# A change to a kernel

A Trainium2 kernel in Tile. Each change is traced through the code before it is run; then its result is given, and at the end why.

## The inputs

From the reference program:

~~~python
D_MODEL = 1024
BATCH = 1
SEQ = 512
DEPTH = 2
HEAD_DIM = 64
HGRN_WIDTH = D_MODEL // 4
HGRN_HEADS = HGRN_WIDTH // HEAD_DIM
HGRN_CHUNK = 64
FOURIER_WIDTH = D_MODEL // 4
FOURIER_GROUPS = FOURIER_WIDTH // HEAD_DIM
ATTN_WIDTH = D_MODEL // 2
ATTN_HEADS = ATTN_WIDTH // HEAD_DIM
MIX_WIDTH = HGRN_WIDTH + FOURIER_WIDTH + ATTN_WIDTH
DILATED_PATTERNS = ((128, 1), (512, 4), (2048, 16))
ROPE_THETA = 10000.0
D_FF = 4 * D_MODEL
RMS_EPS = 1e-6
NEG_BIG = -1e30
IN_SPLITS = (HGRN_WIDTH, HGRN_WIDTH, HGRN_WIDTH, HGRN_WIDTH, HGRN_WIDTH, FOURIER_WIDTH, ATTN_WIDTH, ATTN_WIDTH, ATTN_WIDTH)
IN_WIDTH = sum(IN_SPLITS)
SPLIT_POINTS = [sum(IN_SPLITS[:i + 1]) for i in range(len(IN_SPLITS) - 1)]
kernel_name = "hybrid_hgrn2_fnet_dilated_attn_encoder"
_drawn_inputs = setup_inputs
def setup_inputs(seed: int = 0) -> dict:
    key = jax.random.key(seed)
    ks = jax.random.split(key, 10)
    f32 = jnp.float32
    x = jax.random.normal(ks[0], (BATCH, SEQ, D_MODEL), f32)
    positions = jnp.broadcast_to(jnp.arange(SEQ, dtype=jnp.int32)[None, :], (BATCH, SEQ))
    attn_norm_w = 1.0 + 0.02 * jax.random.normal(ks[1], (DEPTH, D_MODEL), f32)
    w_in = jax.random.normal(ks[2], (DEPTH, D_MODEL, IN_WIDTH), f32) * D_MODEL ** -0.5
    hgrn_lower_bounds = 0.5 * jax.random.normal(ks[3], (DEPTH, 2, HGRN_WIDTH), f32)
    w_out = jax.random.normal(ks[4], (DEPTH, MIX_WIDTH, D_MODEL), f32) * MIX_WIDTH ** -0.5
    mlp_norm_w = 1.0 + 0.02 * jax.random.normal(ks[5], (DEPTH, D_MODEL), f32)
    w_up = jax.random.normal(ks[6], (DEPTH, D_MODEL, D_FF), f32) * D_MODEL ** -0.5
    w_down = jax.random.normal(ks[7], (DEPTH, D_FF, D_MODEL), f32) * D_FF ** -0.5
    final_norm_w = 1.0 + 0.02 * jax.random.normal(ks[8], (D_MODEL,), f32)
    return {"x": x, "positions": positions, "attn_norm_w": attn_norm_w, "w_in": w_in,
            "hgrn_lower_bounds": hgrn_lower_bounds, "w_out": w_out, "mlp_norm_w": mlp_norm_w,
            "w_up": w_up, "w_down": w_down, "final_norm_w": final_norm_w}
def setup_inputs(seed=0):
    import zlib
    import numpy as np
    out = dict(_drawn_inputs(seed))
    spreads = {}
    factors = {'attn_norm_w': 3.82, 'hgrn_lower_bounds': 5.764, 'final_norm_w': 2.994}
    for name, (base, spread) in spreads.items():
        noise = np.random.default_rng([zlib.crc32(name.encode()), seed]).standard_normal(out[name].shape)
        drawn = base * np.exp(spread * noise) if base else spread * noise
        out[name] = __import__('jax').numpy.asarray(drawn.astype(out[name].dtype))
    for name, factor in factors.items():
        out[name] = (out[name] * factor).astype(out[name].dtype)
    return out
~~~

## The kernel

This version passes the check below.

~~~python
import itertools
import math
from contextlib import ExitStack
import numpy as np
import concourse.bacc as bacc
import concourse.bass as bass
import concourse.tile as tile
from concourse import mybir
from concourse.bass_utils import run_bass_kernel_spmd
F32 = mybir.dt.float32
FR = mybir.dt.float32r
I32 = mybir.dt.int32
U8 = mybir.dt.uint8
AF = mybir.ActivationFunctionType
OP = mybir.AluOpType
PSUM = bass.MemoryType.PSUM
DRAM = bass.MemoryType.DRAM
D = 1024
S = 512
DEPTH = 2
DFF = 4096
P = 128
KT = D // P
EPS = 1e-6
NEG = -1e30
MAGIC = 12582912.0
NLEV = 5
COLD = 258
LN = (3.0, 3.5, 8.0)
LH = (8.0, 5.0, 2.0, 3.0, 1.0, 2.5)
LA = (2.5, 3.0, 0.8, 1.6, 0.8)
LM = 2.0
HP = 400
DEEP = 2
START = "ho{}1"
QUANT = 4
BUFS = {"g": 26, "pt": 4, "th": 3, "tq": 3, "ta": 5, "rs": 6, "fss": 4, "ast": 6, "hw": 2,
        "wraw": 3, "wh": 2, "wl": 2, "xh": 1, "xl": 1, "rb": 1, "rr": 1, "pre": 2}
PBUFS = {"mm": 2, "sc": 1, "tr": 2}
ROUND = ("mm", "sc0", "sc1", "mm", "sc2", "sc3")
def _split12(a):
    a = np.asarray(a, np.float64)
    m, e = np.frexp(a)
    h = np.ldexp(np.rint(m * 4096.0), e - 12)
    l = (a - h).astype(np.float32).astype(np.float64)
    m, e = np.frexp(l)
    l = np.ldexp(np.rint(m * 4096.0), e - 12)
    return h.astype(np.float32), l.astype(np.float32)
def _constants():
    c = {}
    cf = np.zeros((P, 132), np.float32)
    cf[:, :128] = np.eye(P)
    cf[:, 128] = 1.0 / D
    cf[:64, 129] = 1.0 / 64
    cf[64:, 130] = 1.0 / 64
    inv = (10000.0 ** (-np.arange(0, 64, 2) / 64)).astype(np.float32)
    cf[:, 131] = np.tile(inv, 4)
    c["c_misc"] = cf
    u = np.arange(896)[None, :] - 384
    p = np.arange(P)[:, None]
    d = np.abs(u - p)
    cnt = (d <= 64).astype(int) + ((d % 4 == 0) & (d <= 256)) + (d % 16 == 0)
    lnc = np.full((P, 896), NEG, np.float32)
    lnc[cnt > 0] = np.log(cnt[cnt > 0].astype(np.float64)).astype(np.float32)
    c["c_lnc"] = lnc
    sel = np.zeros((P, 4, P), np.float32)
    for ch in range(4):
        for f in range(32):
            sel[32 * ch + f, ch, f::32] = 1.0
    c["c_sel"] = sel
    m = np.zeros((P, NLEV, 32), np.float32)
    s = (np.arange(P) % 32)[:, None]
    t = np.arange(32)[None, :]
    for lv in range(NLEV):
        b = 1 << lv
        m[:, lv] = (s // (2 * b) == t // (2 * b)) & (s // b != t // b)
    c["c_mask"] = m
    k = np.arange(64)
    ang = 2 * np.pi * (np.outer(k, k) % 64) / 64
    d1 = np.zeros((P, 2, P))
    for g in range(2):
        d1[64 * g:64 * g + 64, 0, 64 * g:64 * g + 64] = np.cos(ang) / 8.0
        d1[64 * g:64 * g + 64, 1, 64 * g:64 * g + 64] = np.sin(ang) / 8.0
    c["c_d1"] = np.stack(_split12(d1))
    tt = np.arange(S)
    sidx = np.arange(COLD)
    ang = 2 * np.pi * (np.outer(tt, sidx) % S) / S
    c2 = np.stack([np.cos(ang), np.sin(ang)]) / math.sqrt(S)
    c2 = c2.reshape(2, 4, P, COLD).transpose(0, 2, 1, 3)
    h, l = _split12(c2)
    c["c_d2"] = np.ascontiguousarray(np.stack([h[0], l[0], h[1], l[1]]).reshape(4, P, 4 * COLD))
    return c
def _inv2pi_parts():
    num = 159154943091895335768883763372514362034459645740456448747667344058896797634226535
    den = 10 ** len(str(num))
    out, tot = [], 0
    for sh in (14, 12, 12, 12, 12):
        num <<= sh
        q = num // den
        num -= q * den
        tot += sh
        out.append(float(q) * 2.0 ** (-tot))
    return out
class Trunk:
    def __init__(self, ctx, tc, t):
        self.tc, self.nc, self.t = tc, tc.nc, t
        pool = lambda name, bufs, **kw: ctx.enter_context(tc.tile_pool(name=name, bufs=bufs, **kw))
        self.cp = pool("cp", 1)
        self.ps = pool("ps", 1, space=PSUM)
        self.dr = pool("dr", 2, space=DRAM)
        self.clk = 0.0
        self.evt = {}
        self.wlist = self.weight_order()
        self.wnext = []
        self.fresh = []
        self.run()
    def mm(self, out, a, b, **kw):
        n = 1
        for d in out.shape[1:]:
            n *= d
        rate = 2400.0 * (128 // a.shape[0]) if b.dtype == FR else 600.0 * 128.0 / max(32, out.shape[0])
        self.clk += max(n / rate, 0.026)
        self.nc.tensor.matmul(out, a, b, **kw)
    def tp(self, out, a, ident):
        self.clk += 0.107
        self.nc.tensor.transpose(out, a, ident)
    def weave(self, streams):
        live = [[g, 0.0] for g in streams]
        while live:
            while self.fresh:
                live.insert(0, [self.fresh.pop(), 0.0])
            times = [self.evt.get(w, 1e9) if isinstance(w, str) else w for _, w in live]
            i = next((i for i, w in enumerate(times) if w <= self.clk), None)
            if i is None:
                i = min(range(len(live)), key=lambda j: times[j])
                assert times[i] < 1e9, [w for _, w in live]
                self.clk = times[i]
            try:
                live[i][1] = next(live[i][0])
            except StopIteration:
                live.pop(i)
    def psum(self, tag, name):
        if tag[:2] == "sc":
            return self.four[:, int(tag[2]), :]
        return self.ps.tile([P, 512], F32, tag=tag, name=name, bufs=PBUFS[tag])
    def quad(self, name):
        return self.ps.tile([P, 4, 512], F32, tag="sc", name=name, bufs=PBUFS["sc"])
    def buf(self, tag, shape, name, dt=F32):
        return self.cp.tile(shape, dt, tag=tag, name=name, bufs=BUFS[tag])
    def xk(self, k):
        return self.x[k // 2][:, k % 2, :]
    def setup(self):
        nc, cp, t = self.nc, self.cp, self.t
        self.one = cp.tile([P, 1], F32, name="one")
        nc.vector.memset(self.one, 1.0)
        self.preload(AF.Exp, self.one)
        self.nw = cp.tile([P, 2, DEPTH, KT], F32, name="nw")
        nc.gpsimd.dma_start(self.nw, t["nw"])
        lbp = cp.tile([P, DEPTH, 4], F32, name="lbp")
        nc.gpsimd.dma_start(lbp, t["lb"])
        self.lower_bounds(lbp)
        self.new_x("in")
        self.prefetch([lambda: nc.sync.dma_start(self.xk(0), t["x"][:, 0, :]), None])
        for k in range(1, KT):
            nc.sync.dma_start(self.xk(k), t["x"][:, k, :])
        self.misc = cp.tile([P, 132], F32, name="misc")
        nc.sync.dma_start(self.misc, t["c_misc"])
        self.ident = self.misc[:, 0:128]
    def preload(self, func, src):
        nc = self.nc
        self.nc.scalar.activation(self.buf("pre", [P, 1], f"pre{len(self.wlist)}_{func.name}"), src, func)
    def setup_mixers(self):
        nc, cp, t = self.nc, self.cp, self.t
        self.lnc = cp.tile([P, 896], F32, name="lnc")
        self.mask = cp.tile([P, NLEV, 32], U8, name="mask")
        pos_i = self.buf("tq", [P, P], "pos_i", I32)
        for c in range(4):
            nc.gpsimd.dma_start(pos_i[32 * c:32 * c + 32], t["pos"][c:c + 1, :].to_broadcast([32, P]))
        mf = self.buf("tq", [P, NLEV, 32], "mask_f")
        nc.sync.dma_start(mf, t["c_mask"])
        sel = self.buf("g", [P, 4, P], "sel")
        nc.sync.dma_start(sel, t["c_sel"])
        nc.sync.dma_start(self.lnc, t["c_lnc"])
        nc.vector.tensor_copy(self.mask, mf)
        self.fresh.append(self.rope_tables(pos_i, sel))
    def new_x(self, name):
        self.x = [self.buf("g", [P, 2, S], f"x_{name}{i}") for i in range(KT // 2)]
    def lower_bounds(self, lbp):
        nc, cp = self.nc, self.cp
        m = cp.tile([P, 4], F32, name="lbm")
        e = cp.tile([P, DEPTH, 4], F32, name="lbe")
        r = cp.tile([P, 4], F32, name="lbr")
        self.lb = cp.tile([P, DEPTH, 4], F32, name="lbv")
        self.oml = cp.tile([P, DEPTH, 4], F32, name="oml")
        nc.vector.tensor_tensor(m, lbp[:, 0], lbp[:, 1], op=OP.max)
        nc.vector.tensor_tensor(e, lbp, m[:, None, :].to_broadcast([P, DEPTH, 4]), op=OP.subtract)
        nc.scalar.activation(e, e, AF.Exp)
        nc.vector.tensor_tensor(r, e[:, 0], e[:, 1], op=OP.add)
        nc.vector.reciprocal(r, r)
        nc.vector.tensor_tensor(e, e, r[:, None, :].to_broadcast([P, DEPTH, 4]), op=OP.mult)
        nc.vector.tensor_tensor(self.lb[:, 0], e[:, 0], e[:, 0], op=OP.subtract)
        nc.vector.tensor_tensor(self.lb[:, 1], e[:, 0], e[:, 1], op=OP.add)
        nc.vector.tensor_tensor(self.lb[:, 1], self.lb[:, 1], e[:, 0], op=OP.subtract)
        nc.vector.tensor_scalar(self.oml, self.lb, -1.0, 1.0, op0=OP.mult, op1=OP.add)
    def rope_tables(self, pos_i, sel):
        nc, cp = self.nc, self.cp
        v = nc.vector
        tl = self.buf("g", [P, 8, P], "rope_t")
        ang, acc, prod, rnd, a2 = (tl[:, i, :] for i in range(5))
        trig = tl[:, 5:7, :]
        a1 = self.buf("g", [P, P], "rope_a1", FR)
        v.tensor_copy(ang, pos_i)
        v.tensor_scalar(ang, ang, self.misc[:, 131:132], None, op0=OP.mult)
        v.tensor_copy(a1, ang)
        a1 = a1.bitcast(F32)
        v.tensor_tensor(a2, ang, a1, op=OP.subtract)
        c = _inv2pi_parts()
        v.tensor_scalar(acc, a1, c[4], None, op0=OP.mult)
        for a, k in ((a2, 3), (a1, 3), (a2, 2)):
            v.scalar_tensor_tensor(acc, a, c[k], acc, op0=OP.mult, op1=OP.add)
        for a, k in ((a1, 2), (a2, 1), (a1, 1), (a2, 0), (a1, 0)):
            v.tensor_scalar(prod, a, c[k], None, op0=OP.mult)
            v.tensor_scalar(rnd, prod, MAGIC, MAGIC, op0=OP.add, op1=OP.subtract)
            v.tensor_tensor(prod, prod, rnd, op=OP.subtract)
            v.tensor_tensor(acc, acc, prod, op=OP.add)
        rope = self.buf("g", [P, 2, S], "rope")
        self.rope = self.dr.tile([P, 2, S], F32, tag="drope", name="drope", bufs=1)
        for i, off in enumerate((0.25, 0.0)):
            if off:
                v.tensor_scalar(prod, acc, off, None, op0=OP.add)
            else:
                v.tensor_copy(prod, acc)
            for _ in range(2):
                v.tensor_scalar(rnd, prod, MAGIC, MAGIC, op0=OP.add, op1=OP.subtract)
                v.tensor_tensor(prod, prod, rnd, op=OP.subtract)
            tr = trig[:, i, :]
            nc.scalar.activation(tr, prod, AF.Sin, scale=2.0 * math.pi)
        yield "rb00"
        for i in range(2):
            tr = trig[:, i, :]
            ps = self.psum("tr", f"rope_ps{i}")
            for ch in range(4):
                self.mm(ps[:, ch * P:(ch + 1) * P], sel[:, ch, :], tr, start=True, stop=True)
            nc.scalar.activation(rope[:, i, :], ps, AF.Copy)
        nc.scalar.dma_start(self.rope, rope)
        self.evt["rope"] = self.clk
    def weight_order(self):
        w, o = self.t, []
        for l in range(DEPTH):
            for i in (4, 0, 1, 5, 2, 3, 6, 7, 8, 9, 18, 19, 20, 21, 10, 11, 12, 13, 14, 15, 16, 17, 22, 23):
                o.append((w["w_in"][l, i], f"in{l}_{i}"))
            for i in range(2):
                o.append((i, f"fc{l}_{i}"))
            for m in range(KT):
                o.append((w["w_out"][l, m], f"wo{l}_{m}"))
            for hf in range(2):
                for f in range(16):
                    o.append((w["w_up"][l, 16 * hf + f], f"up{l}_{16 * hf + f}"))
                if l < DEPTH - 1:
                    for m in range(KT):
                        for c in range(2):
                            o.append((w["w_dn"][hf, m, c], f"dn{l}_{hf}{m}{c}"))
                else:
                    for q in range(4):
                        for c in range(4):
                            o.append((w["w_dt"][hf, q, c], f"dt{l}_{hf}{q}{c}"))
        return o
    def prefetch(self, after=(None,)):
        nc = self.nc
        if not self.wlist:
            return
        src, name = self.wlist.pop(0)
        h = self.buf("wh", [P, 1032], f"wh_{name}", FR)
        l = self.buf("wl", [P, 1032], f"wl_{name}", FR)
        if isinstance(src, int):
            nc.gpsimd.dma_start(h, self.t["c_d2"][2 * src])
            nc.gpsimd.dma_start(l, self.t["c_d2"][2 * src + 1])
        else:
            raw = self.buf("wraw", [P, 1024], f"wr_{name}")
            n = 1024 // len(after)
            for i, then in enumerate(after):
                cs = slice(i * n, (i + 1) * n)
                nc.sync.dma_start(raw[:, cs], src[:, cs])
                nc.scalar.activation(h[:, cs], raw[:, cs], AF.Copy)
                nc.vector.tensor_tensor(l[:, cs], raw[:, cs], h[:, cs].bitcast(F32), op=OP.subtract)
                if then:
                    then()
        self.wnext.append((name, h, l))
    def weights(self, name, ahead=True):
        if not self.wnext:
            self.prefetch()
        n, h, l = self.wnext.pop(0)
        assert n == name, (n, name)
        if ahead and not self.wnext:
            self.prefetch()
        return h, l
    def mac3(self, out, triples, start, stop, by_tile=False):
        if by_tile:
            for i, tr in enumerate(triples):
                yield from self.mac3(out, [tr], start and i == 0, stop and i == len(triples) - 1)
                yield 0.0
            return
        seq = [(ah, bh) for ah, al, bh, bl in triples]
        seq += [(ah, bl) for ah, al, bh, bl in triples]
        seq += [(al, bh) for ah, al, bh, bl in triples]
        for i, (a, b) in enumerate(seq):
            self.mm(out, a, b, start=start and i == 0, stop=stop and i == len(seq) - 1, skip_group_check=True)
            if i % QUANT == QUANT - 1:
                yield 0.0
    def rsqrt_small(self, ps, n, name):
        nc = self.nc
        v = nc.vector
        m = self.buf("rs", [P, 8], f"m_{name}")[:, :n]
        s = self.buf("rs", [P, 8], f"s_{name}")[:, :n]
        y = self.buf("rs", [P, 8], f"y_{name}")[:, :n]
        v.tensor_scalar(m, ps, EPS, None, op0=OP.add)
        nc.scalar.activation(s, m, AF.Sqrt)
        v.reciprocal(y, s)
        v.tensor_tensor(s, y, y, op=OP.mult)
        v.tensor_tensor(s, s, m, op=OP.mult)
        v.tensor_scalar(s, s, -0.5, 1.5, op0=OP.mult, op1=OP.add)
        v.tensor_tensor(y, y, s, op=OP.mult)
        return y
    def norm_operands(self, which, layer):
        nc = self.nc
        xh = self.buf("xh", [P, KT, S], f"xh{which}{layer}", FR)
        xl = self.buf("xl", [P, KT, S], f"xl{which}{layer}", FR)
        acc = self.buf("th", [P, S], f"nacc{which}{layer}")
        for k in range(KT):
            w = self.nw[:, which, layer, k:k + 1]
            nc.scalar.activation(xh[:, k, :], self.xk(k), AF.Copy, scale=w)
            nc.vector.scalar_tensor_tensor(xl[:, k, :], self.xk(k), w, xh[:, k, :].bitcast(F32),
                                           op0=OP.mult, op1=OP.subtract)
        if which + layer == 0:
            self.prefetch()
        for k in range(KT):
            if k == 0:
                nc.scalar.activation(acc, self.xk(k), AF.Square)
            else:
                sq = self.buf("th", [P, S], f"nsq{which}{layer}{k}")
                nc.scalar.activation(sq, self.xk(k), AF.Square)
                nc.vector.tensor_tensor(acc, acc, sq, op=OP.add)
        self.xh, self.xl = xh, xl
        self.preload(AF.Sqrt, sq[:, 0:1])
        self.acc = acc
    def norm_stats(self, which, layer):
        nc = self.nc
        acc = self.acc
        yield self.clk + (LN[2] if which + layer == 0 else LN[0])
        ps = self.psum("tr", f"nps{which}{layer}")
        for it in range(4):
            self.mm(ps[:, it:it + 1], acc[:, it * P:(it + 1) * P], self.misc[:, 128:129], start=True, stop=True)
        with self.tc.high_priority():
            rcol = self.rsqrt_small(ps[:, 0:4], 4, f"n{which}{layer}")
            if which == 0:
                self.preload(AF.Sigmoid, rcol[:, 0:1])
        yield self.clk + LN[1]
        ps2 = self.psum("tr", f"nbc{which}{layer}")
        for it in range(4):
            self.mm(ps2[:, it * P:(it + 1) * P], rcol[:, it:it + 1].to_broadcast([P, P]), self.ident,
                    start=True, stop=True)
        rb = self.buf("rb", [P, S], f"rb{which}{layer}")
        nc.scalar.activation(rb, ps2, AF.Copy)
        self.rcol, self.rb = rcol, rb
        self.evt[f"rb{which}{layer}"] = self.clk
    def proj_T(self, name, by_tile=False, tag="mm"):
        h, l = self.weights(name)
        ps = self.psum(tag, f"mm_{name}")
        yield from self.mac3(ps, [(h[:, k * P:(k + 1) * P], l[:, k * P:(k + 1) * P], self.xh[:, k, :], self.xl[:, k, :])
                                  for k in range(KT)], True, True, by_tile)
        return ps
    def proj_tok(self, names, name, xh, xl, evac, tags=("mm", "mm")):
        n = len(tags)
        ps = [self.psum(tag, f"mt_{name}{i}") for i, tag in enumerate(tags)]
        reg = [ps[it * n // 4][:, (it * n % 4) // n * 256:(it * n % 4) // n * 256 + 256] for it in range(4)]
        end = len(names) - (2 if n == 4 else 1)
        for c in range(end + 1):
            hl = [self.weights(wn) for wn in (names[c:] if c == end else names[c:c + 1])]
            for it in range(4):
                ss = slice(it * P, (it + 1) * P)
                for i, (h, l) in enumerate(hl):
                    yield from self.mac3(reg[it],
                                         [(xh(4 * (c + i) + k)[:, ss], xl(4 * (c + i) + k)[:, ss], h[:, k * 256:(k + 1) * 256],
                                           l[:, k * 256:(k + 1) * 256]) for k in range(4)],
                                         c + i == 0 and (n == 4 or it % 2 == 0), c + i == len(names) - 1)
                if c == end and n == 4:
                    evac(it, reg[it])
        if n < 4:
            for it in range(4):
                evac(it, reg[it])
    def hgrn_proj(self, layer, p):
        nc = self.nc
        v = nc.vector
        tags = (("mm", "mm", "sc0"), ("sc1", "sc2", "sc3"))[p]
        zq = yield from self.proj_T(f"in{layer}_{4 + p}", p == 0, tags[0])
        zz = []
        self.fresh.append(self.hgrn_gates(layer, p, zq, zz))
        for j in range(2):
            zz.append((yield from self.proj_T(f"in{layer}_{2 * p + j}", False, tags[1 + j])))
        self.evt[f"zp{layer}{p}"] = self.clk
    def hgrn_gates(self, layer, p, zq, zz):
        nc = self.nc
        v = nc.vector
        yield f"rb0{layer}"
        yield f"zp{layer}{p}"
        with self.tc.high_priority(offset=HP):
            qn = self.buf("th", [P, S], f"hqn{layer}{p}")
            v.tensor_tensor(qn, zq, self.rb, op=OP.mult)
            sg = self.buf("th", [P, S], f"hqs{layer}{p}")
            nc.scalar.activation(sg, qn, AF.Sigmoid)
            qq = self.buf("g", [P, 2, S], f"hq_{layer}{p}")
            for j in range(2):
                lo = slice(64 * j, 64 * j + 64)
                ot = slice(64 - 64 * j, 128 - 64 * j)
                v.tensor_tensor(qq[lo, j, :], qn[lo], sg[lo], op=OP.mult)
                nc.gpsimd.dma_start(qq[ot, j, :], qq[lo, j, :])
            q = self.buf("g", [P, 2, S], f"hx{layer}{p}")
            k = self.buf("g", [P, 2, S], f"hy{layer}{p}")
            f = self.buf("g", [P, 2, S], f"hf{layer}{p}")
            for j in range(2):
                h = 2 * p + j
                zs = self.buf("th", [P, S], f"hzs{layer}{h}")
                v.tensor_tensor(zs, zz[j], self.rb, op=OP.mult)
                sp = self.buf("th", [P, S], f"hsp{layer}{h}")
                nc.scalar.activation(sp, zs, AF.Sigmoid)
                nc.scalar.activation(zs, zs, AF.Sigmoid, scale=-1.0)
                om = self.oml[:, layer, h:h + 1]
                v.tensor_scalar(k[:, j, :], zs, om, None, op0=OP.mult)
                nc.scalar.activation(f[:, j, :], sp, AF.Identity, scale=om, bias=self.lb[:, layer, h:h + 1])
                self.late = v.tensor_tensor(q[:, j, :], qq[:, j, :], f[:, j, :], op=OP.mult)
            self.hgrn_pad(0, k)
        self.hg = getattr(self, "hg", {})
        self.hg[p] = (q, k, f, qq)
        self.evt[f"hz{layer}{p}"] = self.clk + LH[0]
    def hgrn_pad(self, lv, k):
        for lo in (0, 64):
            half = lambda z: z[lo:lo + 64].rearrange("p j s -> p (j s)").rearrange("p (n e b) -> p n e b", e=2, b=1 << lv)[:, :, lo // 64, :]
            self.nc.scalar.activation(half(self.kp[lv]), half(k), AF.Copy)
    def hgrn_values(self, layer):
        nc = self.nc
        self.hv = self.buf("g", [P, 4, 256], f"hv{layer}")
        self.gs = self.buf("g", [P, 2, S], f"gs{layer}")
        def ev(it, ps):
            nc.scalar.activation(self.hv[:, it, :], ps, AF.Copy, scale=self.rcol[:, it:it + 1])
        yield from self.proj_tok([f"in{layer}_6", f"in{layer}_7"], f"hi{layer}",
                                 lambda k: self.xh[:, k, :], lambda k: self.xl[:, k, :], ev)
        self.evt[f"hv{layer}"] = self.clk + 1.0
    def hgrn_gate(self, layer, p):
        nc = self.nc
        v = nc.vector
        zg = yield from self.proj_T(f"in{layer}_{8 + p}")
        gn = self.buf("th", [P, S], f"hgn{layer}{p}")
        v.tensor_tensor(gn, zg, self.rb, op=OP.mult)
        sg = self.buf("th", [P, S], f"hgs{layer}{p}")
        nc.scalar.activation(sg, gn, AF.Sigmoid)
        v.tensor_tensor(self.gs[:, p, :], gn, sg, op=OP.mult)
        self.evt[f"hg{layer}{p}"] = self.clk + 1.0
    def hgrn_levels(self, layer, p):
        nc = self.nc
        v, mm = nc.vector, self.mm
        yield f"hz{layer}{p}"
        q, k, f, qq = self.hg[p]
        turns = itertools.cycle((("tr",), ("sc0", "sc1"))[p])
        tot = f.rearrange("p j s -> p (j s)")
        tots = qq.rearrange("p j s -> p (j s)")
        toff = 0
        wt = self.buf("hw", [P, 2, 4, 32], f"hw{layer}{p}")
        def groups(ps, kk, qq):
            for j in range(2):
                for it in range(4):
                    for g in range(4):
                        c0 = it * P + g * 32
                        cc = j * 128 + it * 32
                        mm(ps[32 * g:32 * g + 32, cc:cc + 32], kk[:, j, c0:c0 + 32], qq[:, j, c0:c0 + 32],
                           start=True, stop=True, skip_group_check=True)
        ps = self.psum(next(turns), f"hd{layer}{p}")
        groups(ps, k, qq)
        nc.scalar.activation(wt.rearrange("p a b c -> p (a b c)"), ps[:, 0:256], AF.Copy)
        yield 0.0
        at = f.rearrange("p j (a b) -> p j a b", b=P)
        hb = None
        blk = 1
        for lv in range(7):
            if lv < NLEV:
                ps = self.psum(next(turns), f"hl{layer}{p}{lv}")
                groups(ps, self.kp[lv], q)
            elif blk == 32:
                hb = [self.psum(next(turns), f"hb{layer}{p}{j}") for j in range(2)]
                for j in range(2):
                    for it in range(4):
                        for w in range(2):
                            c0 = it * P + 64 * w
                            cs = slice(c0, c0 + 64)
                            mm(hb[j][64 * w:64 * w + 32, cs], k[0:64, j, c0:c0 + 32], q[0:64, j, cs], start=True, stop=True, skip_group_check=True)
                            mm(hb[j][64 * w + 32:64 * w + 64, cs], k[64:128, j, c0 + 32:c0 + 64], q[64:128, j, cs], start=True, stop=True, skip_group_check=True)
            else:
                for j in range(2):
                    for it in range(4):
                        c0, c1, c2 = it * P, it * P + 64, it * P + 128
                        mm(hb[j][0:64, c1:c2], k[0:64, j, c0:c1], q[0:64, j, c1:c2], start=True, stop=True, skip_group_check=True)
                        mm(hb[j][64:128, c0:c1], k[64:128, j, c1:c2], q[64:128, j, c0:c1], start=True, stop=True, skip_group_check=True)
                for j in range(2):
                    nc.scalar.activation(at[:, j].rearrange("p a b -> p (a b)"), hb[j], AF.Copy)
            nb = S // blk
            te = tot.rearrange("p (n e) -> p n e", e=2)
            if lv > 0:
                new = tots[:, toff:toff + 2 * nb]
                v.tensor_tensor(new, te[:, :, 0], te[:, :, 1], op=OP.mult)
                toff += 2 * nb
                tot = new
                te = tot.rearrange("p (n e) -> p n e", e=2)
            with self.tc.high_priority(offset=HP):
                for z, odd, lo in ((k, 0, 0), (k, 1, 64), (q, 1, 0), (q, 0, 64)):
                    zv = z[lo:lo + 64].rearrange("p j s -> p (j s)").rearrange("p (n e b) -> p n e b", e=2, b=blk)
                    dst = zv[:, :, odd, :]
                    v.tensor_tensor(dst, dst, te[lo:lo + 64, :, 1 - odd, None].to_broadcast([64, nb, blk]), op=OP.mult)
                    if z is k and lo == 64 and lv + 1 < NLEV:
                        self.hgrn_pad(lv + 1, k)
            if lv < NLEV:
                v.copy_predicated(wt.rearrange("p a b c -> p (a b) c"), self.mask[:, lv, None, :].to_broadcast([P, 8, 32]),
                                  ps[:, 0:256].rearrange("p (a c) -> p a c", c=32))
            blk *= 2
            yield self.clk + LH[1]
        af = at.rearrange("p j a b -> p (j a) b")
        for g in range(4):
            gs = slice(32 * g, 32 * g + 32)
            v.tensor_copy(af[gs, :, gs], wt[gs].rearrange("p j a b -> p (j a) b"))
        te = tot.rearrange("p (n e) -> p n e", e=2)
        new = tots[:, toff:toff + 8]
        v.tensor_tensor(new, te[:, :, 0], te[:, :, 1], op=OP.mult)
        new = new.rearrange("p (j a) -> p j a", j=2)
        kt = self.buf("g", [P, 2, 4, P], f"hkt{layer}{p}")
        st = self.buf("ta", [P, 2, 4, 64], f"hst{layer}{p}")
        nc.gpsimd.memset(st[0:64, :, 0, :], 0.0)
        nc.gpsimd.memset(st[64:128, :, 3, :], 0.0)
        for j in range(2):
            ps = self.psum(next(turns), f"hk{layer}{p}{j}")
            for a in range(4):
                self.tp(ps[:, a * P:(a + 1) * P], k[:, j, a * P:(a + 1) * P], self.ident)
            nc.scalar.activation(kt[:, j].rearrange("p a b -> p (a b)"), ps, AF.Copy)
        yield self.clk + LH[2]
        yield f"hv{layer}"
        ps = self.psum(next(turns), f"hs{layer}{p}")
        pss = ps.rearrange("p (j a c) -> p j a c", j=2, a=4)
        for j in range(2):
            h = 2 * p + j
            for a in range(3):
                for dr in range(2):
                    lo = 64 * dr
                    mm(pss[lo:lo + 64, j, a + dr, :], kt[:, j, a + dr, lo:lo + 64], self.hv[:, a + dr, 64 * h:64 * h + 64],
                       start=True, stop=True, skip_group_check=True)
        v.tensor_copy(st[0:64, :, 1, :], pss[0:64, :, 0, :])
        v.tensor_copy(st[64:128, :, 2, :], pss[64:128, :, 3, :])
        for j in range(2):
            for a in (1, 2):
                v.scalar_tensor_tensor(st[0:64, j, a + 1, :], st[0:64, j, a, :], new[0:64, j, a:a + 1], pss[0:64, j, a, :],
                                       op0=OP.mult, op1=OP.add)
                b = 3 - a
                v.scalar_tensor_tensor(st[64:128, j, b - 1, :], st[64:128, j, b, :], new[64:128, j, b:b + 1], pss[64:128, j, b, :],
                                       op0=OP.mult, op1=OP.add)
        yield self.clk + LH[3]
        if p:
            yield f"ho{layer}0"
        po = self.psum(f"sc{2 + p}", f"ho{layer}{p}")
        for it in range(4):
            ss = slice(it * P, (it + 1) * P)
            for j in range(2):
                h = 2 * p + j
                mm(po[64 * j:64 * j + 64, ss], self.hv[:, it, 64 * h:64 * h + 64], at[:, j, it, :],
                   start=it == 0, stop=False, skip_group_check=True)
            for j in range(2):
                mm(po[64 * j:64 * j + 64, ss], st[:, j, it, :], q[:, j, ss], start=False, stop=it == 3, skip_group_check=True)
        sq = self.buf("ta", [P, S], f"hsq{layer}{p}")
        nc.scalar.activation(sq, po, AF.Square)
        yield self.clk + LH[4]
        pn = self.psum(next(turns), f"hn{layer}{p}")
        for it in range(4):
            mm(pn[:, 2 * it:2 * it + 2], sq[:, it * P:(it + 1) * P], self.misc[:, 129:131], start=True, stop=True)
        r = self.rsqrt_small(pn[:, 0:8], 8, f"h{layer}{p}")
        yield self.clk + LH[5]
        yield f"hg{layer}{p}"
        pb = self.psum(next(turns), f"hbc{layer}{p}")
        for it in range(4):
            for j in range(2):
                mm(pb[64 * j:64 * j + 64, it * P:(it + 1) * P], r[:, 2 * it + j:2 * it + j + 1].to_broadcast([P, 64]), self.ident,
                   start=True, stop=True, skip_group_check=True)
        rg = self.buf("ta", [P, S], f"hrg{layer}{p}")
        v.tensor_tensor(rg, self.gs[:, p, :], pb, op=OP.mult)
        og = self.buf("ta", [P, S], f"hog{layer}{p}")
        v.tensor_tensor(og, rg, po, op=OP.mult)
        self.mix_in(layer, p, og)
        self.evt[f"ho{layer}{p}"] = self.clk
    def mix_in(self, layer, k, val):
        m = self.buf("g", [P, 2, S], f"mix{layer}{k}", FR)
        self.nc.scalar.activation(m[:, 0, :], val, AF.Copy)
        self.nc.vector.tensor_tensor(m[:, 1, :], val, m[:, 0, :].bitcast(F32), op=OP.subtract)
        self.mix[k] = m
        self.evt[f"mix{layer}{k}"] = self.clk + LM
    def rope_scale(self, layer):
        nc = self.nc
        self.rr = self.buf("rr", [P, 2, S], f"rr{layer}")
        nc.scalar.dma_start(self.rr, self.rope)
        for i in range(2):
            nc.gpsimd.tensor_tensor(self.rr[:, i, :], self.rr[:, i, :], self.rb, op=OP.mult)
    def attn_qk(self, layer, g, which):
        nc = self.nc
        v = nc.vector
        base = 10 + 4 * g + 2 * which
        cos, sin = self.rr[:, 0, :], self.rr[:, 1, :]
        sc = 0.125 if which == 0 else 1.0
        p1 = yield from self.proj_T(f"in{layer}_{base}")
        r0 = self.buf("tq", [P, S], f"r0{which}{layer}{g}")
        r1 = self.buf("tq", [P, S], f"r1{which}{layer}{g}")
        v.tensor_tensor(r0, p1, cos, op=OP.mult)
        v.tensor_tensor(r1, p1, sin, op=OP.mult)
        p2 = yield from self.proj_T(f"in{layer}_{base + 1}")
        hh = self.buf("g", [P, 2, S], f"qkh{which}{layer}{g}", FR)
        ll = self.buf("g", [P, 2, S], f"qkl{which}{layer}{g}", FR)
        for i, (r, tri, op) in enumerate(((r0, sin, OP.subtract), (r1, cos, OP.add))):
            tb = self.buf("tq", [P, S], f"rb{which}{layer}{g}{i}")
            v.tensor_tensor(tb, p2, tri, op=OP.mult)
            v.tensor_tensor(r, r, tb, op=op)
            nc.scalar.activation(hh[:, i, :], r, AF.Copy, scale=sc)
            v.scalar_tensor_tensor(ll[:, i, :], r, sc, hh[:, i, :].bitcast(F32), op0=OP.mult, op1=OP.subtract)
        return hh, ll
    def attn_proj(self, layer, g):
        q = yield from self.attn_qk(layer, g, 0)
        k = yield from self.attn_qk(layer, g, 1)
        self.qk[g] = q + k
        self.evt[f"qk{layer}{g}"] = self.clk + LA[0]
    def attn_values(self, layer, g):
        nc = self.nc
        va = self.buf("g", [P, 4, 256], f"va{layer}{g}")
        def ev(it, ps):
            nc.scalar.activation(va[:, it, :], ps, AF.Copy, scale=self.rcol[:, it:it + 1])
        yield from self.proj_tok([f"in{layer}_{18 + 2 * g}", f"in{layer}_{19 + 2 * g}"], f"cv{layer}{g}",
                                 lambda k: self.xh[:, k, :], lambda k: self.xl[:, k, :], ev)
        self.va[g] = va
        self.evt[f"va{layer}{g}"] = self.clk + 1.0
    def attn_heads(self, layer):
        nc = self.nc
        v, mm = nc.vector, self.mm
        sets = [(g, it) for g in range(2) for it in range(4)]
        n = len(sets)
        sc_t, ready, pts, mix = {}, {}, {}, {}
        def score(i):
            g, it = sets[i]
            qh, ql, kh, kl = self.qk[g]
            ss = slice(it * P, (it + 1) * P)
            nm = f"{layer}{g}{it}"
            sc4 = self.quad(f"sc{nm}")
            sc = [sc4[:, h, :] for h in range(4)]
            prod = [(a, b, j) for a, b in ((qh, kh), (qh, kl), (ql, kh)) for j in range(2)]
            for r, (a, b, j) in enumerate(prod):
                for h in range(4):
                    lo = slice(32 * h, 32 * h + 32)
                    mm(sc[h], a[lo, j, ss], b[lo, j, :], start=r == 0, stop=r == len(prod) - 1)
            for h in range(4):
                tt = self.buf("ta", [P, S], f"at{nm}{h}")
                st4 = self.buf("ast", [P, 4], f"ast{nm}{h}")
                v.tensor_tensor_reduce(tt, sc[h], self.lnc[:, 384 - it * P:384 - it * P + S], 1.0, -3e38, OP.add, OP.max, st4[:, 0:1])
                v.tensor_scalar(st4[:, 1:2], st4[:, 0:1], -1.0, None, op0=OP.mult)
                nc.scalar.activation(tt, tt, AF.Exp, bias=st4[:, 1:2], accum_out=st4[:, 2:3])
                v.reciprocal(st4[:, 3:4], st4[:, 2:3])
                v.tensor_scalar(tt, tt, st4[:, 3:4], None, op0=OP.mult)
                sc_t[4 * i + h] = tt
                ready[4 * i + h] = self.clk + LA[1] + LA[4] * h
        def turn(j):
            i, h = divmod(j, 4)
            g, it = sets[i]
            pt = pts[j] = self.buf("pt", [P, 4, P], f"pt{layer}{g}{it}{h}")
            tt = sc_t.pop(j)
            tr = self.psum("tr", f"at_tr{layer}{g}{it}{h}")
            for jt in range(4):
                self.tp(tr[:, jt * P:(jt + 1) * P], tt[:, jt * P:(jt + 1) * P], self.ident)
            nc.scalar.activation(pt, tr.rearrange("p (a b) -> p a b", b=P), AF.Copy)
            ready["t", j] = self.clk + LA[2]
        def value(i):
            g, it = sets[i]
            ss = slice(it * P, (it + 1) * P)
            if it == 0:
                mix[g] = [self.buf("g", [P, 2, S], f"mix{layer}{4 + 2 * g + pr}", FR) for pr in range(2)]
            o, va = self.psum("tr", f"ao{layer}{g}{it}"), self.va[g]
            first = True
            for pr in range(2):
                for jt in range(4):
                    for j in range(2):
                        h = 2 * pr + j
                        mm(o[64 * j:64 * j + 64, pr * P:(pr + 1) * P], va[:, jt, 64 * h:64 * h + 64], pts[4 * i + h][:, jt, :],
                           start=pr == 0 and jt == 0, stop=jt == 3, skip_group_check=True)
            for pr in range(2):
                m, ov = mix[g][pr], o[:, pr * P:(pr + 1) * P]
                nc.scalar.activation(m[:, 0, ss], ov, AF.Copy)
                v.tensor_tensor(m[:, 1, ss], ov, m[:, 0, ss].bitcast(F32), op=OP.subtract)
                if it == 3:
                    self.mix[4 + 2 * g + pr] = m
                    self.evt[f"mix{layer}{4 + 2 * g + pr}"] = self.clk + LM
        si = ti = vi = 0
        while vi < n:
            pick = []
            if ti >= 4 * vi + 4:
                pick.append((ready["t", 4 * vi + 3], 2))
            if ti < 4 * si and ti < 4 * vi + BUFS["pt"]:
                pick.append((ready[ti], 1))
            if si < n and 4 * si - ti < BUFS["ta"]:
                g, it = sets[si]
                w = 0.0
                if it == 0:
                    for e in (f"qk{layer}{g}", f"va{layer}{g}", START.format(layer)):
                        yield e
                pick.append((0.0, 0))
            now = [c for w, c in pick if w <= self.clk]
            if not now:
                yield min(w for w, c in pick)
                continue
            c = max(now)
            if c == 2:
                value(vi)
                vi += 1
            elif c == 1:
                turn(ti)
                ti += 1
            else:
                score(si)
                si += 1
            yield 0.0
    def fourier(self, layer):
        nc, t = self.nc, self.t
        v = nc.vector
        us = []
        d1 = self.buf("tq", [P, 2, 256], f"d1{layer}", FR)
        nc.gpsimd.dma_start(d1, t["c_d1"].rearrange("h p a b -> p h (a b)"))
        for p in range(2):
            pu = yield from self.proj_T(f"in{layer}_{22 + p}")
            u = self.buf("g", [P, 2, S], f"fu{layer}{p}", FR)
            nc.scalar.activation(u[:, 0, :], pu, AF.Copy)
            v.tensor_tensor(u[:, 1, :], pu, u[:, 0, :].bitcast(F32), op=OP.subtract)
            us.append(u)
        yield self.clk + 1.5
        ab = []
        for it in range(4):
            ps = self.psum("mm", f"f1{layer}{it}")
            ss = slice(it * P, (it + 1) * P)
            for p in range(2):
                yield from self.mac3(ps[:, p * 256:(p + 1) * 256], [(us[p][:, 0, ss], us[p][:, 1, ss], d1[:, 0, :], d1[:, 1, :])], p == 0, True)
            tm = self.buf("th", [P, S], f"ft{layer}{it}")
            nc.scalar.activation(tm, ps, AF.Copy, scale=self.rcol[:, it:it + 1])
            a = self.buf("g", [P, 2, 2, 256], f"fab{layer}{it}", FR)
            nc.scalar.activation(a[:, 0].rearrange("p a b -> p (a b)"), tm, AF.Copy)
            v.tensor_tensor(a[:, 1].rearrange("p a b -> p (a b)"), tm, a[:, 0].rearrange("p a b -> p (a b)").bitcast(F32), op=OP.subtract)
            ab.append(a)
            yield 0.0
        yield self.clk + 2.5
        pq = [None, None]
        for i in range(2):
            ch, cl = self.weights(f"fc{layer}_{i}")
            for p in range(2):
                ps = self.psum("mm", f"f2{layer}{p}{i}")
                yield from self.mac3(ps[:, 0:COLD], [(ab[it][:, 0, p, i * P:(i + 1) * P], ab[it][:, 1, p, i * P:(i + 1) * P],
                                                     ch[:, it * COLD:(it + 1) * COLD], cl[:, it * COLD:(it + 1) * COLD]) for it in range(4)], True, True)
                if i == 0:
                    cc = self.buf("tq", [P, S], f"fq{layer}{p}")
                    nc.scalar.activation(cc[:, 0:257], ps[:, 0:257], AF.Copy)
                    pq[p] = cc
                else:
                    yy = self.buf("th", [P, S], f"fy{layer}{p}")
                    v.tensor_tensor(yy[:, 0:257], pq[p][:, 0:257], ps[:, 0:257], op=OP.subtract)
                    v.tensor_tensor(yy[:, 511:256:-1], pq[p][:, 1:256], ps[:, 1:256], op=OP.add)
                    self.mix_in(layer, 2 + p, yy)
                    yield self.clk + (1.5 if p == 0 else 0.0)
    def side(self, layer):
        yield f"ho{layer}0"
        yield f"ho{layer}1"
        yield from self.attn_heads(layer)
    def main(self, layer):
        nc = self.nc
        self.mix = [None] * 8
        self.qk, self.va = {}, {}
        self.four = self.quad(f"hgrn{layer}")
        self.kp = [self.buf("g", [P, 2, S], f"kp{layer}{lv}") for lv in range(NLEV)]
        for lv in range(NLEV):
            nc.gpsimd.memset(self.kp[lv], 0.0)
        self.norm_operands(0, layer)
        self.fresh.append(self.norm_stats(0, layer))
        if layer == 0:
            self.setup_mixers()
        yield from self.hgrn_proj(layer, 0)
        yield from self.hgrn_proj(layer, 1)
        yield from self.hgrn_values(layer)
        yield from self.hgrn_gate(layer, 0)
        yield from self.hgrn_gate(layer, 1)
        yield from self.attn_values(layer, 0)
        yield from self.attn_values(layer, 1)
        if layer == 0:
            yield "rope"
        self.rope_scale(layer)
        yield from self.attn_proj(layer, 0)
        yield from self.attn_proj(layer, 1)
        yield from self.fourier(layer)
        yield from self.out_proj(layer)
        yield from self.mlp(layer)
    def out_mac(self, ps, h, l, ks):
        return self.mac3(ps, [(h[:, k * P:(k + 1) * P], l[:, k * P:(k + 1) * P], self.mix[k][:, 0, :], self.mix[k][:, 1, :])
                              for k in ks], 0 in ks, KT - 1 in ks)
    def out_proj(self, layer):
        nc = self.nc
        src = self.t["x"] if layer == 0 else self.spill
        self.new_x(f"a{layer}")
        part = []
        for m in range(KT):
            if m == 0:
                for i in range(2):
                    h, l = self.weights(f"wo{layer}_{i}", i == 0)
                    ps = self.psum("mm", f"mo{layer}{i}")
                    yield from self.out_mac(ps, h, l, (0, 1, 2, 3, 4, 5))
                    part.append((h, l, ps))
                for k in (6, 7):
                    yield f"mix{layer}{k}"
                    yield from self.out_mac(part[0][2], *part[0][:2], (k,))
                self.prefetch()
                ps = part[0][2]
            elif m == 1:
                h, l, ps = part[1]
                yield from self.out_mac(ps, h, l, (6, 7))
            else:
                h, l = self.weights(f"wo{layer}_{m}")
                ps = self.psum("mm", f"mo{layer}{m}")
                yield from self.out_mac(ps, h, l, range(KT))
            xo = self.buf("tq", [P, S], f"xo{layer}{m}")
            nc.sync.dma_start(xo, src[:, m, :])
            nc.vector.tensor_tensor(self.xk(m), xo, ps, op=OP.add)
    def mlp_act(self, layer, f, ps):
        nc = self.nc
        r = self.buf("ta", [P, S], f"mr{layer}{f}")
        nc.vector.scalar_tensor_tensor(r, ps, 0.0, self.rb, op0=OP.max, op1=OP.mult)
        a = self.buf("g", [P, 2, S], f"ma{layer}{f}", FR)
        nc.scalar.activation(r, r, AF.Square)
        nc.scalar.activation(a[:, 0, :], r, AF.Copy)
        nc.vector.tensor_tensor(a[:, 1, :], r, a[:, 0, :].bitcast(F32), op=OP.subtract)
        return a
    def mlp(self, layer):
        nc = self.nc
        last = layer == DEPTH - 1
        self.four = self.quad(f"mlp{layer}")
        self.norm_operands(1, layer)
        self.fresh.append(self.norm_stats(1, layer))
        if last:
            self.xt = [self.buf("g", [P, D], f"xtok{it}") for it in range(4)]
            self.fresh.append(self.x_tok())
        for half in range(2):
            a, ps = [], []
            for f in range(16):
                ps.append((yield from self.proj_T(f"up{layer}_{half * 16 + f}", half == 0 and f == 0, ROUND[f % 6])))
                if half == 0 and f < 3:
                    continue
                yield f"rb1{layer}"
                while ps:
                    a.append(self.mlp_act(layer, half * 16 + len(a), ps.pop(0)))
            if last:
                if half == 0:
                    yield "xtok"
                if half == 1:
                    fw = self.buf("g", [P, D], "fw")
                    nc.sync.dma_start(fw, self.t["fw"].to_broadcast([P, D]))
                    xo = [self.buf("g", [P, D], f"fo{it}") for it in range(4)]
                    ss = [self.buf("fss", [P, 8], f"fss{it}") for it in range(4)]
                for q in range(4):
                    def ev(it, ps, q=q):
                        cs = slice(q * 256, (q + 1) * 256)
                        d = self.xt[it][:, cs]
                        nc.vector.tensor_tensor(d, d, ps, op=OP.add)
                        if half == 1:
                            st = ss[it]
                            o = xo[it][:, cs]
                            nc.scalar.activation(o, d, AF.Square, accum_out=st[:, q:q + 1])
                            if q == 3:
                                with self.tc.high_priority(offset=HP):
                                    r = self.final_scale(it, st)
                            if q < 3:
                                nc.vector.tensor_tensor(o, d, fw[:, cs], op=OP.mult)
                            if 0 < q < 3:
                                nc.vector.tensor_tensor(st[:, q:q + 1], st[:, q:q + 1], st[:, q - 1:q], op=OP.add)
                            if q == 3:
                                nc.scalar.activation(xo[it][:, 0:512], xo[it][:, 0:512], AF.Copy, scale=r)
                                nc.sync.dma_start(self.t["out"][it * P:(it + 1) * P, 0:512], xo[it][:, 0:512])
                                nc.vector.scalar_tensor_tensor(o, d, r, fw[:, cs], op0=OP.mult, op1=OP.mult)
                                nc.vector.tensor_scalar(xo[it][:, 512:768], xo[it][:, 512:768], r, None, op0=OP.mult)
                                nc.sync.dma_start(self.t["out"][it * P:(it + 1) * P, 512:], xo[it][:, 512:])
                    tags = ("mm", "mm", "tr", "sc0") if half == 1 and q == 3 else (("mm", "mm"), ("sc0", "sc1"), ("sc2", "sc3"))[q % 3]
                    yield from self.proj_tok([f"dt{layer}_{half}{q}{c}" for c in range(4)], f"dt{half}{q}",
                                             lambda k: a[k][:, 0, :], lambda k: a[k][:, 1, :], ev, tags)
            else:
                for m in range(KT):
                    ps = self.psum(ROUND[m % 6], f"md{layer}{half}{m}")
                    for c in range(2):
                        h, l = self.weights(f"dn{layer}_{half}{m}{c}")
                        yield from self.mac3(ps, [(h[:, k * P:(k + 1) * P], l[:, k * P:(k + 1) * P], a[8 * c + k][:, 0, :], a[8 * c + k][:, 1, :])
                                                  for k in range(8)], c == 0, c == 1)
                    nc.vector.tensor_tensor(self.xk(m), self.xk(m), ps, op=OP.add)
    def x_tok(self):
        nc = self.nc
        yield self.clk + 20.0
        for it in range(4):
            for hf in range(2):
                ps = self.psum("tr", f"xt{it}{hf}")
                for k in range(4):
                    self.tp(ps[:, k * P:(k + 1) * P], self.xk(4 * hf + k)[:, it * P:(it + 1) * P], self.ident)
                nc.vector.tensor_copy(self.xt[it][:, hf * 512:(hf + 1) * 512], ps)
                yield self.clk + 4.0
        self.evt["xtok"] = self.clk
    def final_scale(self, it, st):
        v = self.nc.vector
        m, s, y, e = (st[:, i:i + 1] for i in (4, 5, 6, 7))
        r = st[:, 0:1]
        v.tensor_tensor(s, st[:, 2:3], st[:, 3:4], op=OP.add)
        v.tensor_scalar(m, s, 1.0 / D, EPS, op0=OP.mult, op1=OP.add)
        self.nc.scalar.activation(s, m, AF.Sqrt)
        v.reciprocal(y, s)
        v.scalar_tensor_tensor(e, y, m, y, op0=OP.mult, op1=OP.mult)
        v.tensor_scalar(e, e, -0.5, 1.5, op0=OP.mult, op1=OP.add)
        v.tensor_tensor(r, y, e, op=OP.mult)
        return r
    def run(self):
        self.setup()
        for layer in range(DEPTH):
            self.weave([self.hgrn_levels(layer, 0), self.hgrn_levels(layer, 1), self.side(layer), self.main(layer)])
            if layer + 1 < DEPTH:
                self.spill = self.dr.tile([P, KT, S], F32, tag="spill", name=f"spill{layer}", bufs=1)
                for k in range(KT // 2):
                    self.nc.gpsimd.dma_start(self.spill[:, 2 * k:2 * k + 2, :], self.x[k])
def _layout(x, positions, attn_norm_w, w_in, hgrn_lower_bounds, w_out, mlp_norm_w, w_up, w_down, final_norm_w):
    a = {}
    cc = np.ascontiguousarray
    a["x"] = cc(np.asarray(x).reshape(S, KT, P).transpose(2, 1, 0))
    a["pos"] = cc(np.asarray(positions).reshape(4, P))
    nw = np.stack([np.asarray(attn_norm_w), np.asarray(mlp_norm_w)])
    a["nw"] = cc(nw.reshape(2, DEPTH, KT, P).transpose(3, 0, 1, 2))
    a["fw"] = cc(np.asarray(final_norm_w).reshape(1, D))
    lb = np.asarray(hgrn_lower_bounds).reshape(DEPTH, 2, 4, 64)
    a["lb"] = cc(lb.transpose(1, 3, 0, 2).reshape(P, DEPTH, 4))
    def chunk_T(w, cols):
        k = w.shape[0] // P
        return w[:, cols].reshape(k, P, len(cols)).transpose(1, 0, 2).reshape(P, -1)
    def chunk_tok(w, cols, k0):
        return chunk_T(w[k0 * P:(k0 + 4) * P], cols)
    w_in = np.asarray(w_in)
    r = np.arange
    aq, ai, azf, azb, ag, bu, cq, ck, cv = 0, 256, 512, 768, 1024, 1280, 1536, 2048, 2560
    out = np.empty((DEPTH, 24, P, 1024), np.float32)
    for l in range(DEPTH):
        w = w_in[l]
        ch = []
        for h in range(4):
            ch.append(chunk_T(w, np.concatenate([azf + 64 * h + r(64), azb + 64 * h + r(64)])))
        for p in range(2):
            ch.append(chunk_T(w, aq + P * p + r(P)))
        for c in range(2):
            ch.append(chunk_tok(w, ai + r(256), 4 * c))
        for p in range(2):
            ch.append(chunk_T(w, ag + P * p + r(P)))
        for g in range(2):
            for b in (cq, ck):
                for hf in range(2):
                    cols = np.concatenate([b + 64 * (4 * g + h) + 32 * hf + r(32) for h in range(4)])
                    ch.append(chunk_T(w, cols))
        for g in range(2):
            for c in range(2):
                ch.append(chunk_tok(w, cv + 256 * g + r(256), 4 * c))
        for p in range(2):
            ch.append(chunk_T(w, bu + P * p + r(P)))
        for i, c in enumerate(ch):
            out[l, i] = c
    a["w_in"] = out
    w_out = np.asarray(w_out)
    a["w_out"] = cc(w_out.reshape(DEPTH, KT, P, KT, P).transpose(0, 3, 2, 1, 4).reshape(DEPTH, KT, P, 1024))
    w_up = np.asarray(w_up)
    a["w_up"] = cc(w_up.reshape(DEPTH, KT, P, 32, P).transpose(0, 3, 2, 1, 4).reshape(DEPTH, 32, P, 1024))
    w_down = np.asarray(w_down)
    a["w_dn"] = cc(w_down[0].reshape(2, 2, 8, P, KT, P).transpose(0, 4, 1, 3, 2, 5).reshape(2, KT, 2, P, 1024))
    a["w_dt"] = cc(w_down[1].reshape(2, 4, 4, P, 4, 256).transpose(0, 4, 1, 3, 2, 5).reshape(2, 4, 4, P, 1024))
    a.update(_constants())
    return a
def build(arrays):
    nc = bacc.Bacc("TRN2", target_bir_lowering=False, num_devices=1)
    t = {}
    for name, a in arrays.items():
        t[name] = nc.dram_tensor(f"in_{name}", a.shape, mybir.dt.from_np(a.dtype), kind="ExternalInput").ap()
    t["out"] = nc.dram_tensor("out_0", (S, D), F32, kind="ExternalOutput").ap()
    with tile.TileContext(nc, schedule_with_timeline_sim=True) as tc:
        with ExitStack() as ctx:
            with tc.manual_schedule(engines={mybir.EngineType.PE}):
                Trunk(ctx, tc, t)
    return nc
def kernel(**inputs):
    arrays = _layout(**inputs)
    nc = build(arrays)
    r = run_bass_kernel_spmd(nc, [{f"in_{k}": v for k, v in arrays.items()}], core_ids=[0])
    return np.asarray(r.results[0]["out_0"]).reshape(1, S, D)
~~~

## The check

Each version is built for the chip and then run in the instruction-level simulator with its race detector on. The run must end, and the outputs must be finite and agree with the reference within bounds. A version can fail by a data race, a semaphore race, a deadlock, NaN or inf, wrong values, a read of memory that it has not written, or a refusal by the build. The simulator fills memory that was never written with NaN and refuses most reads of bytes that still belong to an earlier tile. Tile gives a tile its slot at its first write; tiles of one tag take their slots in the order in which the code first writes them, while other ready work may be reordered; a deadlock over slots is found when the kernel is built.

## Change 1, to the kernel above

~~~diff
--- before.py
+++ after.py
@@ -988,7 +988,7 @@
     t["out"] = nc.dram_tensor("out_0", (S, D), F32, kind="ExternalOutput").ap()
     with tile.TileContext(nc, schedule_with_timeline_sim=True) as tc:
         with ExitStack() as ctx:
-            with tc.manual_schedule(engines={mybir.EngineType.PE}):
+            with tc.manual_schedule(engines={mybir.EngineType.PE, mybir.EngineType.Activation, mybir.EngineType.DVE, mybir.EngineType.Pool, mybir.EngineType.SP}):
                 Trunk(ctx, tc, t)
     return nc
 def kernel(**inputs):
~~~

### Trace

1. The diff has one hunk, in `build`. The engine set of `tc.manual_schedule` grows from PE alone to PE, Activation, DVE, Pool and SP. No tile, shape, index or tag count changes. It touches the issue order on four more queues, and so the slot waits of every tag in `BUFS` and `PBUFS`.

2. The body of `manual_schedule` is not printed. By its use, it holds the named engines to the order in which the code traces them. Semaphores still come from Tile's data and slot dependencies, which are unchanged. Each instruction keeps its operands, so values cannot change. The open question is whether a slot wait now points at an instruction traced later on a pinned queue.

3. Such a cycle needs a tile whose first write is traced while all slots of its tag are held by tiles that still have readers traced later. With PE alone pinned, other engines could run those readers first. Each tag is counted in trace order.

4. Tags `wh`, `wl` (2 slots). `weights` pops weight n and prefetches n+1 while n-1 is fully traced: 2 live. In `proj_tok` with two tags and names 6, 7: end = 1; c=0 holds 6 and prefetches 7; c=1 holds 7 and prefetches 8, after the matmuls of 6. With four tags and names 0..3: end = 2; c=2 takes `names[2:]`, so `weights(2)` prefetches 3 and `weights(3)` prefetches again. That call occurs only at `half == 1 and q == 3` of the last layer, where `wlist` is empty and `prefetch` returns. In `out_proj`, `weights(..., i == 0)` suppresses the third prefetch until wo0's matmuls for k = 6, 7 are traced. The count stays at 2.

5. Tag `th` (3 slots) in `norm_operands`. `acc` takes one slot and lives until the matmuls of `norm_stats`. sq1..sq7 are each written by ACT and read by the next DVE add, so two slots rotate; `preload(AF.Sqrt, sq[:, 0:1])` ends sq7. In `hgrn_gates`: qn, sg die at the `qq` multiplies; zs, sp die within each j. The gates run without a yield after `rb0` is set, by which time `acc` has been read. At most 2 live plus rotation.

6. Tag `tq` (3 slots). `attn_qk` holds r0, r1 and one tb: 3. `pos_i` and `mf` are read in the first part of `rope_tables` and the mask copy, traced long before. `fourier` holds d1, then cc0, cc1: 3, and d1 is dead by then. xo tiles die at the next add.

7. Tag `ta` (5 slots). `score` is allowed when `4 * si - ti < 5` and allocates four tiles. Start: si=0, ti=0, four live. Then 4 - 0 = 4 < 5, so a second `score` can be traced with four unturned tiles: 8 wanted against 5. The fifth tt takes the free slot; the sixth waits on DVE for the release of tile 0, whose last reader is the PE transpose in `turn(0)`, traced later. Does that transpose wait on anything behind the blocked DVE write? It needs tile 0's DVE and ACT work from score 0, traced earlier, and a `tr` slot. On PE it follows score 1's matmuls, which need the `sc` slot released by score 0's reduces, also earlier. So turn(0) runs and frees the slot.

8. The following turns are harder. `turn(0)` ends in an ACT copy `pt <- tr`, traced after all four Exp of score 1. The Exp for h=3 needs the DVE reduce for h=3, which needs a `ta` slot. Score 1 needs three releases: h=1 from turn 0, h=2 from turn 1, h=3 from turn 2. `tr` has 2 slots: turn 0 and turn 1 take both. Turn 2's transposes need a slot freed by the ACT copy of turn 0. That copy sits behind the Exp for h=3 on the pinned ACT queue, which needs turn 2's transposes. The cycle closes.

9. Is score 1 really traced with ti=0? After score 0, `ready[0] = clk + 3.0`; `pick` holds (ready[0], 1) and (0.0, 0), since `w` for score is 0.0. `yield 0.0` passes control, but `side` precedes `main` in `live` and is picked again at once, with clk unchanged. `now = [0]`, so score(1) follows directly with ti=0. The hgrn `ta` tiles are dead by then, giving exactly 5 slots.

10. The remaining tags (`pt`, `ast` with 6 slots, `rs` and `g` among them) can only add waits; `ast` tiles die within each h trip.

11. The cycle ACT Exp (set 1, h=3), DVE reduce, `ta` slot, PE turn 2, `tr` slot, ACT copy of turn 0 is fixed by trace order once Activation is pinned. It holds on every schedule, and slot deadlocks surface at build. The forecast is a deadlock in layer 0 of `attn_heads`.

Verdict before the run: it deadlocks (chance of passing: 6 in 100).

### Result

The version deadlocked.

~~~text
DeadlockException: Deadlock detected!
Tile wr_in0_23_2350 (needed by I-2351, InstDMACopy from kernel.py::283) is waiting for a slot of tag 'wraw' of pool 'cp' (bufs=3); all of that tag's slots are held by wr_in0_16_2014, wr_in0_17_2270, wr_in0_22_2305.
Tile at_tr0002_2002 (needed by I-2003, InstMatmult from kernel.py::126) is waiting for a slot of tag 'tr' of pool 'ps' (bufs=2); all of that tag's slots are held by at_tr0000_1988, at_tr0001_1995.
Tile at0013_1968 (needed by I-1970, InstCustomDveAnt from kernel.py::661) is waiting for a slot of tag 'ta' of pool 'cp' (bufs=5); all of that tag's slots are held by at0002_1908, at0003_1915, at0010_1947, at0011_1954, at0012_1961.
If the tiles on a line above must be live at the same time, raise bufs= for their tag or give some of them another tag.
  line 996, in kernel: nc = build(arrays)
  line 989, in build: with tile.TileContext(nc, schedule_with_timeline_sim=True) as tc:
~~~

## Trying a fix

Steps 7 to 9 found it: at0013 waits for one of five `ta` slots, and at0002's turn waits for one of two `tr` slots. The `wraw` line likely follows from the stall. A `score` needs four slots, so at most one tile may be unturned when it is traced.

~~~diff
--- before.py
+++ after.py
@@ -703,5 +703,5 @@
             if ti < 4 * si and ti < 4 * vi + BUFS["pt"]:
                 pick.append((ready[ti], 1))
-            if si < n and 4 * si - ti < BUFS["ta"]:
+            if si < n and 4 * si - ti + 4 <= BUFS["ta"]:
                 g, it = sets[si]
                 w = 0.0
~~~

Score 1 is now traced only after turns 0 to 2, so its four tiles and the one left fill five `ta` slots, and every release comes earlier in the trace. One of score, turn or value stays eligible at every step. No tile grows, and `g` peaks at 25 in the last MLP. The remaining risk is a pinned wait in layer 1 that this deadlock hid. Chance of passing: 82 in 100.

The patched version passed the check.

The run confirms that the bound cures the deadlock with all five engines pinned; the patched version was not run on a chip. Given up is the tracing of the next `score` ahead of the first three `turn` calls; by count, one earlier `turn` would do, which no run tested. The forecast's "in layer 1" is too narrow: the rest of layer 0, from the attention on, was hidden as well.

## Why change 1 failed

A pinned queue issues in trace order, so no instruction on it may depend, directly or through slot waits on other engines, on an instruction traced later on that queue. The rule follows from the code and the message; the body of `manual_schedule` is not printed. Before the change Activation was unpinned, so the copies `pt <- tr` could be placed before the waiting Exp, and the same bound in `attn_heads` did no harm.

On a chip. The build stops while the instructions are being ordered, so no program exists and nothing reaches a chip.

The trace in hindsight. Step 8 decided it, and step 9 supplied the order that it needs; both hold. Step 5 has one false clause, "The gates run without a yield after `rb0` is set": `hgrn_gates` still yields `zp{layer}{p}` after that. Its `th` tiles are all allocated after this last yield, so the count stands. Step 2 rested on the unprinted `manual_schedule`, and the result agrees with its reading. Step 10 set aside the other tags; the patched version shows that none of them deadlocks with all five engines pinned.

To carry over. When an engine is added to `manual_schedule`, find each place where the code allocates more tiles of a tag than it has slots. Follow the releases through every tag involved, and check whether one needs an instruction on the newly pinned engine that is traced after another instruction there which itself waits, directly or through another engine, for that release.
